# A change to a kernel

A Trainium2 kernel in raw Bass. Each change is traced through the code before it is run; then its result is given, and at the end why.

## The inputs

From the reference program:

~~~python
D_MODEL = 1024
BATCH = 1
SEQ = 1024
DEPTH = 2
GRID_W = 64
CTX_LEN = 256
HEAD_DIM = 64
ROPE_THETA = 10000.0
EPS = 1e-6
ATTN_SCALE = HEAD_DIM ** -0.5
Q_BLOCK = 128
ATT_WIDTH = D_MODEL // 2
ATT_HEADS = ATT_WIDTH // HEAD_DIM
ATT_KV_HEADS = ATT_HEADS // 4
ATT_GROUP = ATT_HEADS // ATT_KV_HEADS
ATT_KV_WIDTH = ATT_KV_HEADS * HEAD_DIM
POOL_WINDOWS = (2, 4, 8, 16)
POOL_WIDTH = D_MODEL // 4
POOL_GROUP_DIM = POOL_WIDTH // len(POOL_WINDOWS)
NA_WIDTH = D_MODEL // 4
NA_HEADS = NA_WIDTH // HEAD_DIM
NA_KH_MAX = 8
NA_KW = 16
MIX_WIDTH = ATT_WIDTH + POOL_WIDTH + NA_WIDTH
IN_SPLITS = (ATT_WIDTH, ATT_KV_WIDTH, ATT_KV_WIDTH, ATT_WIDTH,
             POOL_WIDTH, POOL_WIDTH,
             NA_WIDTH, NA_WIDTH, NA_WIDTH, NA_WIDTH)
IN_OFFSETS = tuple(int(o) for o in np.cumsum((0,) + IN_SPLITS))
IN_WIDTH = IN_OFFSETS[-1]
SPLIT_POINTS = IN_OFFSETS[1:-1]
DEPTH_2 = 1
CHUNK = 64
PLE_DIM = 256
FOX_HEADS = 8
FOX_HEAD_DIM = 64
RWKV_HEADS = 8
DECAY_LORA = 64
def setup_inputs(seed=0):
    out = dict(first_inputs(seed))
    for name, value in second_inputs(seed + 1).items():
        if name != "x":
            out[name + "_2"] = value
    return out
def setup_inputs(seed=0):
    import zlib
    import numpy as np
    out = dict(_drawn_inputs(seed))
    spreads = {}
    factors = {'att_q_gain': 8.0,
     'att_k_gain': 8.0,
     'pool_scale': 3.705,
     'na_q_gain': 8.0,
     'na_k_gain': 8.0,
     'na_rpb': 8.0,
     'k_k_2': 3.84,
     'gn_g_2': 4.255,
     'gn_b_2': 22.029,
     'g_ple_2': 200.0,
     'g_ffn_2': 3.304,
     'conv_b_2': 3.218,
     'p_2': 8.0,
     'w_ple_gate_2': 8.0,
     'w_ple_up_2': 8.0}
    for name, (base, spread) in spreads.items():
        noise = np.random.default_rng([zlib.crc32(name.encode()), seed]).standard_normal(out[name].shape)
        drawn = base * np.exp(spread * noise) if base else spread * noise
        out[name] = __import__('jax').numpy.asarray(drawn.astype(out[name].dtype))
    for name, factor in factors.items():
        out[name] = (out[name] * factor).astype(out[name].dtype)
    return out
~~~

## The kernel

This version passes the check below. Parts that the changes do not touch are left out, as marked.

~~~python
from contextlib import ExitStack
import concourse.bass as bass
import numpy as np
from concourse import mybir
ACT = mybir.ActivationFunctionType
ALU = mybir.AluOpType
AX_X = mybir.AxisListType.X
F32 = mybir.dt.float32
F32R = mybir.dt.float32r
P = 128
D = 1024
KD = D // P
# ... lines 13 to 18 left out
DEPTH = 2
BANK = 512
# ... lines 21 to 25 left out
NA_HEADS = 4
NA_SLOTS = 16
RPB_ROW = 2 * GRID_W - 1
# ... lines 29 to 41 left out
def constants():
# ... lines 43 to 74 left out
    while m < CHUNK:
        lower = (i // (2 * m) == tt // (2 * m)) & (i // m % 2 == 0) & (tt // m % 2 == 1)
        levels.append(lower.astype(np.float32))
# ... lines 78 to 104 left out
class Program:
# ... lines 106 to 116 left out
    def sem(self, name):
        self.names += 1
        self.semaphores.append(self.nc.alloc_semaphore(f"{name}_{self.names}"))
# ... lines 120 to 146 left out
def stream_weights(sp, tile_of, w, n):
    first = tile_of(0, 0)
    sp.dma_start(w.raw[:, 0, :w.half], first[:, :w.half]).then_inc(w.half_loaded, 16)
    sp.dma_start(w.raw[:, 0, w.half:], first[:, w.half:]).then_inc(w.loaded[0], 16)
# ... lines 151 to 158 left out
def part_first(nc, dve, w):
# ... lines 160 to 162 left out
    for j, (b, ks, loaded, parted) in enumerate(pieces):
# ... lines 164 to 207 left out
MAIN = [(0, BANK), (BANK, BANK)]
# ... lines 209 to 277 left out
def gemm_residual(pg, w_of, n, rhs, x, parts, nk, store=None):
    nc = pg.nc
    chunks = BOTH if len(parts) == 2 else MAIN
    with ExitStack() as st:
        w = Weights(pg, st, nk)
        acc_ready, acc_free, stored = pg.sem("acc_ready"), pg.sem("acc_free"), pg.sem("stored")
        with nc.Block() as block:
# ... lines 285 to 294 left out
            def _(dve):
                part_first(nc, dve, w)
                dve.sem_inc(acc_free, 2)
                with dve.Fori(0, n // 2) as i:
                    for b in range(2):
                        dve.wait_ge(acc_ready, 2 * i + b + 3)
                        for c0, cn, scale in parts:
                            tile = flat(x[:, bass.ds(2 * i + b, 1), c0:c0 + cn])
                            s = 1.0 if scale is None else scale(2 * i + b)
                            up = nc.vector.scalar_tensor_tensor(tile, pg.acc[:, b, c0:c0 + cn], s, tile,
                                                                ALU.mult, ALU.add)
# ... lines 306 to 314 left out
def feature_norm(pg, cn, x, h, width, parts, x_dram=None, loads=()):
    nc = pg.nc
    chunks = [c for c in BOTH if c[0] < width]
    with ExitStack() as st:
# ... lines 319 to 332 left out
        with nc.Block() as block:
            @block.sync
            def _(sp):
                for k, here in enumerate(x_loaded):
# ... lines 337 to 371 left out
            def _(dve):
                for k in range(1, KD):
# ... lines 374 to 376 left out
                    nc.vector.tensor_tensor(total[:], total[:], sq[:, k % 2], ALU.add).then_inc(sq_used, 1)
# ... lines 378 to 390 left out
                def part(k):
                    dve.wait_ge(rounded, len(parts) * (k + 1))
                    for c0, cw, a, shift in parts:
                        cols = slice(c0, c0 + cw)
                        nc.vector.scalar_tensor_tensor(lo[:, k, cols], u[:, k % 2, cols], 0.0 if shift is None else shift(k),
                                                       full(hi[:, k, cols]), ALU.add, ALU.subtract).then_inc(parted, 1)
# ... lines 397 to 416 left out
def part_tiles(pg, tiles, dst, loads=()):
# ... lines 418 to 421 left out
    with nc.Block() as block:
# ... lines 423 to 429 left out
        def _(act):
            for k, tile in enumerate(tiles):
                nc.scalar.copy(hi[:, k, 0:tile.shape[-1]], tile).then_inc(rounded, 1)
        @block.vector
        def _(dve):
            for k, tile in enumerate(tiles):
# ... lines 436 to 439 left out
def head_norm(pg, cn, jobs, width, rope):
# ... lines 441 to 444 left out
    with ExitStack() as st:
# ... lines 446 to 454 left out
        with nc.Block() as block:
# ... lines 456 to 460 left out
            def _(act):
                for j, (z, gain) in enumerate(jobs):
# ... lines 463 to 468 left out
            def _(pe):
# ... lines 470 to 486 left out
                for j, (z, gain) in enumerate(jobs):
# ... lines 488 to 491 left out
                        if j >= 1:
                            pe.wait_ge(rot_used, j)
                        for c in range(2):
                            mm = nc.tensor.matmul(pg.aux[:, c, :], cn["rot"][:], z[:, c * BANK:(c + 1) * BANK],
                                                  start=True, stop=True)
                        mm.then_inc(rot_ready, 1)
            @block.vector
            def _(dve):
                dve.wait_ge(rms_ready, 1)
                nc.vector.reciprocal(rstd[:], rstd[:]).then_inc(inverted, 1)
                def scale(j):
                    z, gain = jobs[j]
                    dve.wait_ge(spread_ready, j + 1)
                    nc.vector.scalar_tensor_tensor(z[:, 0:width], z[:, 0:width], gain, pg.acc[:, j % 2, 0:width],
                                                   ALU.mult, ALU.mult).then_inc(normed, 1)
                def turn(j):
                    z, gain = jobs[j]
                    dve.wait_ge(rot_ready, j + 1)
                    if j >= 1:
                        dve.wait_ge(done, j)
                    nc.vector.tensor_tensor(turned[:], flat(pg.aux[:]), cn["sin"][:], ALU.mult).then_inc(rot_used, 1)
                    dve.wait_ge(rot_used, j + 1)
                    dve.wait_ge(level_ready, j + 1)
                    nc.vector.tensor_tensor(z[:, 0:SEQ], level[:], turned[:], ALU.add).then_inc(done, 1)
                scale(0)
                for j in range(n):
                    if j + 1 < n:
                        scale(j + 1)
                    if rope:
                        turn(j)
                dve.wait_ge(normed, n)
                if rope:
                    dve.wait_ge(done, n)
            if rope:
                @block.gpsimd
                def _(pool):
                    for j, (z, gain) in enumerate(jobs):
                        pool.wait_ge(normed, j + 1)
                        if j >= 1:
                            pool.wait_ge(done, j)
                        nc.gpsimd.tensor_tensor(level[:], z[:, 0:SEQ], cn["cos"][:], ALU.mult).then_inc(level_ready, 1)
def to_token_major(pg, cn, groups):
    nc = pg.nc
    turned, copied = pg.sem("turned"), pg.sem("copied")
    with nc.Block() as block:
        @block.tensor
        def _(pe):
            for g, (tiles, dst) in enumerate(groups):
                if g >= 2:
                    pe.wait_ge(copied, g - 1)
                for j, tile in enumerate(tiles):
                    mm = nc.tensor.transpose(pg.aux[:, g % 2, j * P:(j + 1) * P], tile, cn["ident"][:])
                mm.then_inc(turned, 1)
        @block.vector
        def _(dve):
            for g, (tiles, dst) in enumerate(groups):
                dve.wait_ge(turned, g + 1)
                nc.vector.tensor_copy(dst, pg.aux[:, g % 2, 0:len(tiles) * P].rearrange("p (a n) -> p a n", n=P)).then_inc(copied, 1)
class Pair:
    def __init__(self, q, maxima, blocks, v, k=None, keys=None, bias=None):
        self.q, self.k, self.keys, self.maxima, self.blocks, self.v, self.bias = q, k, keys, maxima, blocks, v, bias
def pair_attention(pg, cn, pairs, q_cols, totals, ring, beside=None, mask=None):
    nc = pg.nc
    n = len(pairs)
    own_keys = pairs[0].k is not None
    lag = 2
    exps, blocks, first_exp = [], [], []
    for p, pair in enumerate(pairs):
        first_exp.append(len(exps))
        for q0, qn, tiles in pair.blocks:
            blocks.append((len(exps), len(exps) + len(tiles) - 1, p, q0, qn))
            for i, (t, skip, masked) in enumerate(tiles):
                exps.append((p, len(blocks) - 1, i, t, q0, qn, skip, masked))
    last_of = {blocks[b][1]: b for b in range(len(blocks))}
    pieces = []
    first_piece, rows_before = [], []
    for b, (first, last, p, q0, qn) in enumerate(blocks):
        first_piece.append(len(pieces))
        for qb in range(q0, q0 + qn, P):
            for i, (c0, cw, further) in enumerate(pairs[p].maxima[qb // P]):
# ... lines 572 to 578 stand in the diff
        at = min(at - 1, 2 * first - 3)
        tasks.setdefault(at, []).insert(0, ("row", b))
# ... lines 581 to 604 stand in the diff
        if beside is not None and qn == BANK and i in (6, 7):
            if i == 7:
                dve_adds[e], pool_adds[e] = "pair", "beside"
        elif i > 0:
            pool_adds[e] = "pair" if whole and i == 1 else "more"
        elif not whole:
            pool_adds[e] = "copy"
        pool_before.append(len(pool_adds))
        dve_before.append(len(dve_adds))
    def read_through(e, adds, before):
        return before[e + 2] if adds.get(e + 1) == "pair" else before[e + 1]
    with ExitStack() as st:
        qs, q2 = (pg.sbuf(st, k, [P, 2, 2, q_cols], F32R) for k in ("q_both_parts", "q_and_shift"))
        if own_keys:
            ks, k2 = (pg.sbuf(st, k, [P, 2, 2, SEQ], F32R) for k in ("k_twice", "k_rest_and_one"))
        probs = pg.sbuf(st, "probs", [P, ring, 2, BANK])
        most = max(len(m) for pair in pairs for m in pair.maxima)
        part_max = pg.sbuf(st, "part_max", [P, 2, 4, 2, most])
        neg_max = pg.sbuf(st, "neg_max", [P, 2, 4, 2], F32R)
        inverse = pg.sbuf(st, "inverse", [P, BANK])
        cleared, q_rounded, q_parted = pg.sem("cleared"), pg.sem("q_rounded"), pg.sem("q_parted")
        k_rounded, k_parted = pg.sem("k_rounded"), pg.sem("k_parted")
        max_scored, max_done, max_joined = pg.sem("max_scored"), pg.sem("max_done"), pg.sem("max_joined")
        row_made, row_copied = pg.sem("row_made"), pg.sem("row_copied")
        scored, exp_done, added = pg.sem("scored"), pg.sem("exp_done"), pg.sem("added")
        pool_added, dve_added = pg.sem("pool_added"), pg.sem("dve_added")
        out_copied, summed, inverted = pg.sem("out_copied"), pg.sem("summed"), pg.sem("inverted")
        spread, divided = pg.sem("spread"), pg.sem("divided")
        per_exp = 2 if pairs[0].bias else 1
        halves = (slice(0, HD), slice(HD, P))
        def keys(p, hh):
            return (ks[:, p % 2, hh, :], k2[:, p % 2, hh, :]) if own_keys else pairs[p].keys
        score_slots = (pg.acc[:, 0, 0:2 * BANK], pg.acc[:, 1, BANK:3 * BANK])
        outs = (pg.acc[:, 0, 2 * BANK:3 * BANK], pg.acc[:, 1, 0:BANK])
        def score_tile(e):
            p, blk, i, t, q0, qn, skip, masked = exps[e]
            return score_slots[e % 2].rearrange("p (h n) -> p h n", h=2)[:, :, skip:qn]
        with nc.Block() as block:
            @block.tensor
            def _(pe):
                def maximum(m):
                    b, qb, i, c0, cw, further = pieces[m]
                    p = blocks[b][2]
                    if m == first_piece[b]:
                        pe.wait_ge(q_rounded, 4 * p + 4)
                        if own_keys:
                            pe.wait_ge(k_rounded, 4 * p + 4)
                        if b >= 1:
                            pe.wait_ge(row_copied, b)
                    if m >= 1:
                        pe.wait_ge(max_done, m)
                    for hh in range(2):
                        mm = nc.tensor.matmul(pg.aux[:, hh, 0:cw], qs[halves[hh], p % 2, hh, qb:qb + P],
                                              keys(p, hh)[0][halves[hh], c0:c0 + cw], start=True, stop=not further)
                    for hh in range(2):
                        for j, (lhs, rhs, f0) in enumerate(further):
                            mm = nc.tensor.matmul(pg.aux[:, hh, f0:f0 + rhs.shape[-1]], lhs(hh), rhs, start=False,
                                                  stop=j == len(further) - 1)
                    mm.then_inc(max_scored, 1)
                def row(b):
                    first, last, p, q0, qn = blocks[b]
                    pe.wait_ge(max_joined, b + 1)
                    for j in range(qn // P):
                        for hh in range(2):
                            mm = nc.tensor.matmul(pg.aux[0:1, hh, j * P:(j + 1) * P],
                                                  neg_max[:, b % 2, j, hh:hh + 1], cn["ident_r"][:], start=True, stop=True)
                    mm.then_inc(row_made, 1)
                def scores(e):
                    p, blk, i, t, q0, qn, skip, masked = exps[e]
                    if e == 0:
                        pe.wait_ge(cleared, 3 if own_keys else 1)
                    if e == first_exp[p]:
                        pe.wait_ge(q_parted, 2 * p + 2)
                        if own_keys:
                            pe.wait_ge(k_parted, 2 * p + 2)
                    if i == 0:
                        pe.wait_ge(row_copied, blk + 1)
                    if e >= 2:
                        pe.wait_ge(exp_done, per_exp * (e - 1))
                    at, cols, tile = slice(t * P, (t + 1) * P), slice(q0 + skip, q0 + qn), score_tile(e)
                    for hh in range(2):
                        twice, rest = keys(p, hh)
                        nc.tensor.matmul(tile[:, hh], twice[:, at], qs[:, p % 2, hh, cols], start=True, stop=False)
                        mm = nc.tensor.matmul(tile[:, hh], rest[:, at], q2[:, p % 2, hh, cols], start=False, stop=not masked)
# ... lines 689 to 691 left out
                def values(e):
                    p, blk, i, t, q0, qn, skip, masked = exps[e]
# ... lines 694 to 696 left out
                    for hh in range(2):
                        mm = nc.tensor.matmul(outs[blk % 2][halves[hh], skip:qn], pairs[p].v(t, hh), probs[:, e % ring, hh, skip:qn],
                                              start=i == 0, stop=e == blocks[blk][1])
                    mm.then_inc(added, 1)
                def sums(blk):
                    first, last, p, q0, qn = blocks[blk]
                    pe.wait_ge(out_copied, blk + 1)
                    pe.wait_ge(pool_added, pool_before[last + 1])
                    for hh in range(2):
                        mm = nc.tensor.matmul(outs[blk % 2][halves[hh], 0:qn], pg.ones[:].to_broadcast([P, HD]),
                                              totals[blk % 2][:, hh, 0:qn], start=True, stop=True)
                    mm.then_inc(summed, 1)
                for kind, j, *i in order:
# ... lines 710 to 720 left out
            def _(act):
# ... lines 722 to 731 left out
                def copy_row(b):
                    first, last, p, q0, qn = blocks[b]
# ... lines 734 to 736 left out
                    nc.scalar.copy(q2[HD:HD + 1, p % 2, :, q0:q0 + qn], pg.aux[0:1, :, 0:qn]).then_inc(row_copied, 1)
                def copy_out(blk):
                    first, last, p, q0, qn = blocks[blk]
                    act.wait_ge(added, last + 1)
                    nc.scalar.copy(pairs[p].q[:, q0:q0 + qn], outs[blk % 2][:, 0:qn]).then_inc(out_copied, 1)
                for kind, j, *i in order:
# ... lines 743 to 748 left out
                    elif kind == "scores":
                        p, blk, _, t, q0, qn, skip, masked = exps[j]
# ... lines 751 to 757 left out
                        if pairs[p].bias:
                            for hh in range(2):
                                nc.scalar.activation(probs[:, j % ring, hh, skip:qn], score_tile(j)[:, hh], ACT.Exp,
                                                     bias=pairs[p].bias(t, hh)).then_inc(exp_done, 1)
                        else:
                            nc.scalar.activation(probs[:, j % ring, :, skip:qn], score_tile(j), ACT.Exp).then_inc(exp_done, 1)
            @block.vector
            def _(dve):
# ... lines 766 to 772 left out
                def maximum(m):
                    b, qb, i, c0, cw, further = pieces[m]
                    first, last, p, q0, qn = blocks[b]
                    j, count = (qb - q0) // P, len(pairs[p].maxima[qb // P])
# ... lines 777 to 781 left out
                    if i == count - 1 and j == qn // P - 1:
# ... lines 783 to 785 left out
                def add(e):
                    dve.wait_ge(exp_done, per_exp * (e + 1))
                    if dve_before[e]:
                        former = max(d for d in dve_adds if d < e)
                        dve.wait_ge(pool_added, pool_before[former + 1])
                    nc.vector.tensor_tensor(beside, probs[:, (e - 1) % ring], probs[:, e % ring], ALU.add).then_inc(dve_added, 1)
                def invert(blk, piece):
                    first, last, p, q0, qn = blocks[blk]
                    cols = slice(piece * qn // 4, (piece + 1) * qn // 4)
                    dve.wait_ge(summed, blk + 1)
                    if piece == 0 and blk >= 1:
                        dve.wait_ge(divided, blk)
                    nc.vector.reciprocal(inverse[:, cols], outs[blk % 2][:, cols]).then_inc(inverted, 1)
                    if piece == 3:
                        dve.wait_ge(inverted, 4 * blk + 4)
                        out = pairs[p].q[:, q0:q0 + qn]
                        nc.vector.tensor_tensor(out, out, inverse[:, 0:qn], ALU.mult).then_inc(divided, 1)
                for kind, j, *i in order:
# ... lines 804 to 808 left out
                    elif kind == "invert":
                        invert(j, *i)
                    elif kind == "scores" and j - 1 in dve_adds:
                        add(j - 1)
                dve.wait_ge(divided, len(blocks))
            @block.gpsimd
            def _(pool):
# ... lines 816 to 820 left out
                for e in sorted(pool_adds):
                    p, blk, i, t, q0, qn, skip, masked = exps[e]
                    total, cols = totals[blk % 2], slice(skip, qn)
# ... lines 824 to 829 left out
                    if pool_adds[e] == "copy":
                        add = nc.gpsimd.tensor_copy(total[:, :, cols], probs[:, e % ring, :, cols])
                    elif pool_adds[e] == "pair":
                        add = nc.gpsimd.tensor_tensor(total[:, :, cols], probs[:, (e - 1) % ring, :, cols], probs[:, e % ring, :, cols], ALU.add)
                    elif pool_adds[e] == "beside":
                        pool.wait_ge(dve_added, dve_before[e + 1])
                        add = nc.gpsimd.tensor_tensor(total, total, beside, ALU.add)
                    else:
                        add = nc.gpsimd.tensor_tensor(total[:, :, cols], total[:, :, cols], probs[:, e % ring, :, cols], ALU.add)
                    add.then_inc(pool_added, 1)
# ... lines 840 to 861 left out
def attention(pg, cn, units, groups, cols, tiles, span):
# ... lines 863 to 865 left out
    for g, (u0, count, dst) in enumerate(groups):
        for u in range(u0, u0 + count):
            group_of[u], slot_of[u] = g, u - u0
    for u in range(n):
        first_turn.append(first_turn[-1] + (len(units[u][3]) + 3) // 4)
    with ExitStack() as st:
# ... lines 872 to 881 left out
        with nc.Block() as block:
            @block.tensor
            def _(pe):
                def score_piece(u, i):
# ... lines 886 to 889 left out
                    for j, (lhs, rhs) in enumerate(products):
# ... lines 891 to 905 left out
                def values(g):
                    u0, count, dst = groups[g]
                    last = u0 + count - 1
                    pe.wait_ge(turn_copied, first_turn[last + 1])
# ... lines 910 to 912 left out
                    for j in range(most):
                        s0 = min(s for s in range(count) if len(units[u0 + s][3]) > j)
                        mm = nc.tensor.matmul(value[0:HD, s0 * P:count * P], units[last][3][j],
# ... lines 916 to 929 left out
            def _(dve):
# ... lines 931 to 940 left out
                def invert(u):
                    dve.wait_ge(exp_done, u + 1)
                    nc.vector.reciprocal(inv_sums[:, u % 2:u % 2 + 1], sums[:, u % 2:u % 2 + 1]).then_inc(inv_ready, 1)
                def maximum(u):
                    _, width, biases, _ = units[u]
                    dve.wait_ge(scores_ready, u + 1)
                    for c0, cw, bias in biases:
                        s = pg.acc[:, u % 2, c0:c0 + cw]
                        step.done(nc.vector.tensor_tensor(s, s, bias, ALU.add))
                    nc.vector.tensor_reduce(neg_max[:, u % 2:u % 2 + 1], pg.acc[:, u % 2, 0:width], AX_X, ALU.max,
                                            negate=True).then_inc(max_ready, 1)
                for u in range(n + 2):
                    v = u - 2
                    if 0 <= u - 1 < n:
                        invert(u - 1)
# ... lines 956 to 983 left out
class Modulation:
# ... lines 985 to 1034 left out
    def vector(self, dve):
# ... lines 1036 to 1039 left out
        step.done(nc.vector.tensor_tensor(mod[:], self.pg.aux[:, 0, 0:2 * n].rearrange("p (m s) -> p m s", s=2),
                                          self.bias[:].unsqueeze(2).to_broadcast([P, n, 2]), ALU.add))
        for s, g in enumerate(self.gains):
            step.done(nc.vector.tensor_scalar(g[:], mod[:, KD:2 * KD, s], 1.0, None, ALU.add))
# ... lines 1044 to 1064 left out
def pooling(pg, l, z, out, parts, modulation_in):
# ... lines 1066 to 1068 left out
    with ExitStack() as st:
# ... lines 1070 to 1076 left out
        with nc.Block() as block:
# ... lines 1078 to 1095 left out
            def _(dve):
# ... lines 1097 to 1100 left out
                for s0, n in parts:
# ... lines 1102 to 1104 left out
                    for tile in range(2):
                        src, dst = pad
                        step.done(nc.vector.tensor_copy(src[:, tile, POOL_PAD:POOL_PAD + n], z[:, tile, s0:s0 + n]))
                        for level in range(2 * tile + 2):
# ... lines 1109 to 1113 left out
                            step.done(nc.vector.tensor_tensor(dst[half, tile, lo:hi], src[half, tile, lo - back:hi - back],
                                                              src[half, tile, lo + ahead:hi + ahead], ALU.add))
# ... lines 1116 to 1140 left out
def na_bias(pg, l, table, inner):
# ... lines 1142 to 1144 left out
    with ExitStack() as st:
# ... lines 1146 to 1152 left out
        with nc.Block() as block:
            @block.sync
            def _(sp):
# ... lines 1156 to 1158 left out
                for h in range(NA_HEADS):
                    if h >= 2:
                        sp.wait_ge(flipped, h - 1)
                    for a in range(2):
                        first = (l * NA_HEADS + h) * 15 * RPB_ROW
                        src = bass.AP(rpb.tensor, first, [[1, GRID_W], [RPB_ROW, 15], [1, GRID_W]])
# ... lines 1165 to 1177 left out
            def _(dve):
# ... lines 1179 to 1181 left out
                step.done(nc.vector.tensor_scalar(fill[:], mask[:], -1.0, -NEG, ALU.add, ALU.mult))
                for h in range(NA_HEADS):
# ... lines 1184 to 1188 left out
                    step.done(nc.vector.tensor_tensor(table[:, h], table[:, h], across(fill), ALU.add))
# ... lines 1190 to 1193 left out
def first_block(pg, cn, x_dram):
    nc, I = pg.nc, pg.ins
    with ExitStack() as both:
# ... lines 1197 to 1208 left out
        for l in range(DEPTH):
            last = l == DEPTH - 1
            with ExitStack() as end:
                with ExitStack() as mix:
                    mixed = mixers(pg, cn, l, h, mix, lambda st: None if last else
                                   Modulation(pg, cn, st, l + 1, mods[l + 1], gain_x, gain_c))
                    xT = pg.sbuf(end, "xT", [P, KD, TOK])
                    part_tiles(pg, mixed, h, [(xT[:, :, 0:SEQ], x_dram if l else I["x"]), (xT[:, :, SEQ:TOK], I["ctx"])][:1 if last else 2])
                mod = mods[l]
                parts = [(0, SEQ, lambda t: mod[:, bass.ds(t + 2 * KD, 1), 0])]
                if not last:
                    parts.append((SEQ, CTX, lambda t: mod[:, bass.ds(t + 2 * KD, 1), 1]))
                gemm_residual(pg, weight_tiles(I["w_out"][l]), KD, h, xT, parts, KD, store=x_dram)
                if not last:
                    norm_in(l + 1, xT)
            pg.end_section()
def mixers(pg, cn, l, feats, st, next_modulation):
    nc, I = pg.nc, pg.ins
    last = l == DEPTH - 1
    out_chunks = MAIN if last else BOTH
    q_ctx = 0 if last else CTX // P
    w_in = I["w_in"][l]
    mix = pg.sbuf(st, "mix", [P, 6, TOK], side="right")
    with ExitStack() as att:
# ... lines 1233 to 1235 left out
        with ExitStack() as prep:
            gains = pg.sbuf(prep, "gains", [P, 2])
            cos, sin = pg.sbuf(prep, "cos", [P, SEQ]), pg.sbuf(prep, "sin", [P, SEQ])
            gemm_store(pg, weight_tiles(w_in, 0), 6, feats, mix, BOTH, loads=[(gains[h * HD:(h + 1) * HD, i:i + 1], I[g][l])
                       for h in range(2) for i, g in enumerate(("att_q_gain", "att_k_gain"))]
# ... lines 1241 to 1249 left out
        def query_pair(p):
            kv = p // 2
            maxima = [[(c0, min(428, TOK - c0), []) for c0 in range(0, TOK, 428)] for qb in range(SEQ // P)] + [[(SEQ, CTX, [])] for qb in range(q_ctx)]
            blocks = [(q0, BANK, [(t, 0, False) for t in range(n_tiles)]) for q0, _ in MAIN]
            if q_ctx:
                blocks.append((SEQ, CTX, [(t, 0, False) for t in range(SEQ // P, n_tiles)]))
            return Pair(mix[:, p, 0:SEQ + q_ctx * P], maxima, blocks, lambda t, hh: v_tok[:, t, kv * HD:(kv + 1) * HD],
# ... lines 1257 to 1260 left out
    with ExitStack() as po:
        z = pg.sbuf(po, "z", [P, 2, TOK])
        gemm_store(pg, weight_tiles(w_in, 1280), 2, feats, z, out_chunks)
        pooling(pg, l, z, mix[:, 4:6], [(0, SEQ)] if last else [(0, SEQ), (SEQ, CTX)], next_modulation)
# ... lines 1265 to 1267 left out
    with ExitStack() as na:
        v_tok = pg.sbuf(na, "v_tok", [P, TOK // P, 2 * P])
        z = pg.sbuf(na, "z", [P, 6, TOK])
        with ExitStack() as prep:
            gains = pg.sbuf(prep, "gains", [P, 2])
            gemm_store(pg, weight_tiles(w_in, 1792), 6, feats, z, BOTH, loads=[(gains[h * HD:(h + 1) * HD, i:i + 1], I[g][l])
                       for h in range(2) for i, g in enumerate(("na_q_gain", "na_k_gain"))])
# ... lines 1275 to 1283 left out
        for h in range(NA_HEADS):
            lo, kt = h % 2 * HD, 2 + h // 2
            for qb in range(SEQ // P + q_ctx):
# ... lines 1287 to 1290 left out
                if qb >= SEQ // P:
                    units.append(([(0, CTX, [(q, k_of(SEQ, CTX))])], CTX, [], ctx_v))
                elif 2 <= qb < 6:
                    k0 = (qb - 2) * P
                    units.append(([(0, BANK, [(q, k_of(k0, BANK))]), (BANK, P, [(q, k_of(k0 + BANK, P))]),
# ... lines 1296 to 1299 left out
                else:
                    k0 = 0 if qb < 2 else SEQ - BANK
                    s0 = {0: 7, 1: 5, 6: 3, 7: 1}[qb]
                    units.append(([(0, BANK, [(q, k_of(k0, BANK))]), (BANK, CTX, [(q, k_of(SEQ, CTX))])], BANK + CTX,
                                  [(0, BANK, table[:, h, s0:s0 + 8].rearrange("p a n -> p (a n)"))],
                                  [v_of(k0 // P + t) for t in range(4)] + ctx_v))
                groups.append((len(units) - 1, 1, na_mix[lo:lo + HD, h // 2, qb * P:(qb + 1) * P]))
        attention(pg, cn, units, groups, BANK + P + CTX, 7, 1)
    gemm_gate(pg, weight_tiles(w_in, 2560), 2, feats, na_mix, 0, out_chunks)
    width = SEQ if last else TOK
    return [m[:, t, 0:width] for m in (mix, na_mix) for t in range(m.shape[1])]
def gemm_gated_residual(pg, w_of, n, rhs, y, x, store):
    nc = pg.nc
    with ExitStack() as st:
# ... lines 1314 to 1317 left out
        with nc.Block() as block:
# ... lines 1319 to 1339 left out
            def _(dve):
                part_first(nc, dve, w)
                dve.sem_inc(added, 2)
                with dve.Fori(0, n // 2) as i:
                    for b in range(2):
# ... lines 1345 to 1349 left out
                        nc.vector.tensor_tensor(tile, tile, gate[:, b], ALU.add).then_inc(added, 1)
def gemm_shift(pg, w_of, n, rhs, z, mu):
    nc = pg.nc
    with ExitStack() as st:
# ... lines 1354 to 1358 left out
        with nc.Block() as block:
# ... lines 1360 to 1377 left out
            def _(dve):
# ... lines 1379 to 1383 left out
                with dve.Fori(0, n // 2) as i:
                    for b in range(2):
# ... lines 1386 to 1388 left out
                        nc.vector.scalar_tensor_tensor(flat(z[:, bass.ds(2 * i + b, 1), :]), diff[:, b],
                                                       mu[:, bass.ds(2 * i + b, 1)], raw[:, b, 1:],
                                                       ALU.mult, ALU.add).then_inc(raw_used, 1)
# ... lines 1392 to 1423 left out
def gemm_merge(pg, w_fox, w_rwkv, y, gates_dram, merged, x_load):
# ... lines 1425 to 1427 left out
    with ExitStack() as st:
# ... lines 1429 to 1435 left out
        with nc.Block() as block:
# ... lines 1437 to 1460 left out
            def _(dve):
# ... lines 1462 to 1464 left out
                with dve.Fori(0, KD) as i:
# ... lines 1466 to 1471 left out
                    nc.vector.tensor_tensor(term[:, 0], term[:, 0], term[:, 1], ALU.add).then_inc(summed, 1)
# ... lines 1473 to 1477 left out
def forget_sums(pg, cn, h, c_parts, minus_c):
    nc, I = pg.nc, pg.ins
    n = FOX_TILES * 2
    with ExitStack() as st:
# ... lines 1482 to 1488 left out
        with nc.Block() as block:
# ... lines 1490 to 1526 left out
            def _(dve):
# ... lines 1528 to 1532 left out
                nc.vector.tensor_tensor_scan(c_sum[:], ones[:], logit[:], 0.0, ALU.mult, ALU.add).then_inc(summed, 1)
                dve.wait_ge(c_rounded, 1)
                step.done(nc.vector.tensor_tensor(c_parts[C_LOW:C_LOW + n], c_sum[:], full(c_parts[0:n]), ALU.subtract))
def forgetting_attention(pg, cn, h, yT):
    nc, I = pg.nc, pg.ins
    n_heads, n_tiles = FOX_TILES * 2, SEQ // P
    with ExitStack() as st:
# ... lines 1540 to 1552 left out
        with ExitStack() as prep:
            gains = pg.sbuf(prep, "gains", [P, 2])
            rows, masks = pg.sbuf(prep, "minus_row", [P, n_heads * P]), pg.sbuf(prep, "causal", [P, 2, P])
            gemm_store(pg, weight_tiles(I["w_fox"], FOX_TILES * P), FOX_TILES, h, k, MAIN,
                       loads=[(gains[h * HD:(h + 1) * HD, i:i + 1], I[g][0])
                              for h in range(2) for i, g in enumerate(("g_qnorm_2", "g_knorm_2"))]
# ... lines 1559 to 1561 left out
            head_norm(pg, cn, [(ap[:, t, :], gains[:, i:i + 1]) for i, ap in enumerate((q, k)) for t in range(FOX_TILES)],
                      SEQ, False)
        total = pg.sbuf(st, "total", [P, 2, BANK])
        def forgetting_pair(p):
            maxima = []
            for qb in range(n_tiles):
                pieces, width = [], (qb + 1) * P
                for c0 in range(0, width, BANK):
                    cw = min(BANK, width - c0)
                    further = [(lambda hh: minus_row[:, (2 * p + hh) * P:(2 * p + hh + 1) * P], c_parts[:, c0:c0 + cw], 0)]
                    if c0 + cw == width:
                        further.append((lambda hh: cn["ident_r"][:], causal[:, 0, :], cw - P))
                    pieces.append((c0, cw, further))
                maxima.append(pieces)
            blocks = [(q0, BANK, [(t, max(0, t * P - q0), t * P >= q0) for t in range((q0 + BANK) // P)]) for q0, _ in MAIN]
            return Pair(q[:, p, :], maxima, blocks, lambda t, hh: v_tok[:, t, (2 * p + hh) * HD:(2 * p + hh + 1) * HD], k=k[:, p, :],
# ... lines 1578 to 1588 left out
def rwkv_prepare(pg, cn, z, cols, a_in, b_in, bonus, end_decay):
    nc, I = pg.nc, pg.ins
    with ExitStack() as st:
        lora = pg.sbuf(st, "lora", [P, R_TILES * P])
        running = pg.sbuf(st, "running", [P, SEQ])
        total, before, inv, cur, prev, kk, sq, rk = (
            pg.sbuf(st, k, [P, SEQ]) for k in ("total", "before", "inv_decay", "decay", "prev_decay", "kk", "sq", "r_k"))
# ... lines 1596 to 1602 left out
        with nc.Block() as block:
# ... lines 1604 to 1664 left out
            def _(dve):
# ... lines 1666 to 1668 left out
                for p in range(R_TILES):
# ... lines 1670 to 1678 left out
                    nc.vector.tensor_tensor_scan(total[:], running[:], sig, 0.0, ALU.mult, ALU.add).then_inc(total_ready, 1)
# ... lines 1680 to 1683 left out
                    step.done(nc.vector.tensor_scalar(sig, rate, -1.0, col("k_a_2"), ALU.add, ALU.mult))
                    step.done(stt(k, sig, 1.0, k, ALU.add, ALU.mult))
# ... lines 1686 to 1710 left out
def rwkv_scan(pg, cn, z, a_in, b_in, end_decay):
# ... lines 1712 to 1718 left out
    at = {s: i for i, s in enumerate(inner_steps)}
    at["g", 0] = at[FIRST]
    outer_steps = [(ci, s) for ci in range(2) for s in range(4)]
    order = [(0, s, None) for s in inner_steps]
    for t in range(n_tiles):
        if t + 1 < n_tiles:
            done = 0
            for i, s in enumerate(inner_steps):
                order.append((t + 1, s, None))
                while done < len(outer_steps) and (done + 1) * Q <= (i + 1) * len(outer_steps):
                    order.append((t, None, outer_steps[done]))
                    done += 1
        else:
            order += [(t, None, s) for s in outer_steps]
    with ExitStack() as st:
# ... lines 1734 to 1761 left out
        with nc.Block() as block:
# ... lines 1763 to 1768 left out
            def _(pe):
                def inner(t, s):
                    q = t * Q + at[s]
# ... lines 1772 to 1778 left out
                    elif s == TURN_BK:
                        for i, src in enumerate((b_in, z[:, R_TILES:2 * R_TILES, :])):
# ... lines 1781 to 1790 left out
                    else:
                        kind, j = s
                        if kind == "g":
                            pe.wait_ge(level_ready, t * LEVELS + j + 1)
                            pe.wait_ge(used, t * Q + (at[FIRST] if j == 1 else at["t", j - 1]) + 1)
                        else:
                            pe.wait_ge(used, t * Q + at["g", j] + 1)
                            if j == 1:
                                pe.wait_ge(start_ready, t + 1)
                            else:
                                pe.wait_ge(used, t * Q + at["tt", j - 1] + 1)
# ... lines 1802 to 1807 left out
                def outer(t, ci, s):
# ... lines 1809 to 1813 left out
                    if s == 0:
                        pe.wait_ge(state_ready, n + 1)
                        pe.wait_ge(used, t * Q + at[TURN_V] + 1)
# ... lines 1817 to 1855 left out
                for t, s_in, s_out in order:
# ... lines 1857 to 1861 left out
            def _(dve):
# ... lines 1863 to 1867 left out
                def inner(t, s):
                    q, b = t * Q + at[s], t % 2
# ... lines 1870 to 1882 left out
                    elif s == FIRST:
                        op = tt(inv[:], heads, across(cn["ident"][:]), ALU.add)
                    elif s[0] == "g":
                        op = nc.vector.tensor_copy(g_sb[:], heads)
                    elif s[0] == "t":
                        op = tt(inv[:], inv[:], heads, ALU.add)
                    else:
                        op = tt(inv_t[:, b], inv_t[:, b], heads, ALU.add)
                    op.then_inc(used, 1)
                def outer(t, ci, s):
                    n = 2 * t + ci
                    if s == 3:
# ... lines 1895 to 1898 left out
                        step.done(tt(state[0:HD, :, 0:HD], state[0:HD, :, 0:HD], sums[0:HD, :, 0:HD], ALU.add))
                        step.done(tt(state[HD:P, :, HD:P], state[HD:P, :, HD:P], sums[HD:P, :, HD:P], ALU.add))
                        tt(state[:], state[:], end_decay[:, :, n:n + 1].to_broadcast([P, R_TILES, P]), ALU.mult).then_inc(state_ready, 1)
                for t, s_in, s_out in order:
# ... lines 1903 to 1907 left out
            def _(act):
                for t, s_in, s_out in order:
# ... lines 1910 to 1926 left out
            def _(pool):
                pool.wait_ge(loaded, 48)
                across = lambda m: m.unsqueeze(1).to_broadcast([P, H, P])
                def level(t, j):
                    n = t * LEVELS + j
                    if n >= 2:
                        pool.wait_ge(made, (n - 2) // LEVELS * Q + at["g", (n - 2) % LEVELS] + 1)
                    nc.gpsimd.tensor_tensor(level_t[:, n % 2], ab_t[:], across(levels[:, j, :]), ALU.mult).then_inc(level_ready, 1)
                for t in range(n_tiles):
                    pool.wait_ge(used, t * Q + at[AB] + 1)
# ... lines 1937 to 1940 left out
                    nc.gpsimd.tensor_tensor(inv_t[:, t % 2], level_t[:, t * LEVELS % 2], across(cn["ident"][:]), ALU.add).then_inc(start_ready, 1)
# ... lines 1942 to 1944 left out
def rwkv_finish(pg, cn, z, cols, y, bonus):
    nc, I = pg.nc, pg.ins
    with ExitStack() as st:
# ... lines 1948 to 1953 left out
        with nc.Block() as block:
# ... lines 1955 to 1991 left out
            def _(dve):
# ... lines 1993 to 1999 left out
                for p in range(R_TILES):
# ... lines 2001 to 2008 left out
                    step.done(stt(bonus[:, p, :], y[:, p, :], col("gn_b_2"), bonus[:, p, :], ALU.add, ALU.add))
# ... lines 2010 to 2012 left out
def feed_forward_up(pg, h, conv, conv_b, t0, n, g):
# ... lines 2014 to 2016 left out
    with ExitStack() as st:
# ... lines 2018 to 2023 left out
        with nc.Block() as block:
# ... lines 2025 to 2047 left out
            def _(dve):
# ... lines 2049 to 2055 left out
                with dve.Fori(0, n) as i:
                    for b in range(2):
# ... lines 2058 to 2061 left out
                        nc.vector.tensor_scalar(u[:, b], raw[:, b, 0:SEQ], col(conv[0]), col(conv_b), ALU.mult, ALU.add).then_inc(conv_done, 1)
                        dve.wait_ge(conv_done, 6 * i + 3 * b + 1)
                        stt(u[:, b], raw[:, b, 1:SEQ + 1], col(conv[1]), u[:, b], ALU.mult, ALU.add).then_inc(conv_done, 1)
                        dve.wait_ge(conv_done, 6 * i + 3 * b + 2)
                        stt(u[:, b], raw[:, b, 2:SEQ + 2], col(conv[2]), u[:, b], ALU.mult, ALU.add).then_inc(conv_done, 1)
# ... lines 2067 to 2218 left out
~~~

## The check

Each version is built for the chip and then run in the instruction-level simulator with its race detector on. The run must end, and the outputs must be finite and agree with the reference within bounds. A version can fail by a data race, a semaphore race, a deadlock, NaN or inf, wrong values, a read of memory that it has not written, or a refusal by the build. The simulator fills memory that was never written with NaN and refuses most reads of bytes that still belong to an earlier tile. The race detector takes semaphore waits and drains, with what follows from them, as order. Queue order serves between TensorE's matmuls and transposes, except in the row-tile case below; on another engine it does not order a compute instruction's write after an earlier compute instruction's read, whatever the distance. It also counts as data races, when nothing orders them, two engines on one PSUM bank and 32-partition quadrant, reads included; two matmuls from different row tiles of one tiling mode into one bank and quadrant; and two Pool instructions in which different Q7 cores both read or both write the same 16 partitions, the cores being counted from each operand's start partition. A wait on an engine's compute instruction covers its earlier compute instructions. Most reads of SBUF or PSUM bytes last written under another tensor's name are refused, padding included.

## Change 1, to the kernel above

~~~diff
--- before.py
+++ after.py
@@ -572,7 +572,14 @@
                 pieces.append((b, qb, i, c0, cw, further))
     first_piece.append(len(pieces))
     n_prep = 8 if own_keys else 4
-    tasks = {}
+    tasks, inverting = {}, set()
+    for b, (first, last, p, q0, qn) in enumerate(blocks):
+        begin = 2 * (last + lag) + 3
+        limit = 2 * (blocks[b + 2][0] + lag) if b + 2 < len(blocks) else begin + 6
+        apart = 2 if begin + 6 <= limit else 1
+        for piece in range(4):
+            tasks.setdefault(begin + apart * piece, []).append(("invert", b, piece))
+            inverting.add(begin + apart * piece)
     at = 2 * len(exps)
     for b in reversed(range(len(blocks))):
         first, last, p, q0, qn = blocks[b]
@@ -581,24 +588,24 @@
         at -= 1
         for m in reversed(range(first_piece[b], first_piece[b + 1])):
             at -= 1
+            while at in inverting:
+                at -= 1
             tasks.setdefault(at, []).insert(0, ("max", m))
         at -= 1
         if first == first_exp[p]:
             for i in reversed(range(n_prep)):
                 tasks.setdefault(at - (n_prep - i), []).insert(0, ("prep", p, i))
     order = [task for at in sorted(tasks) if at < 0 for task in tasks[at]]
-    for e in range(len(exps) + lag + 4):
+    for e in range(len(exps) + lag + 6):
         if e < len(exps):
             order.append(("scores", e))
         order += tasks.get(2 * e, [])
         if 0 <= e - lag < len(exps):
             order.append(("values", e - lag))
-        ending = [b for b in range(len(blocks)) if 0 <= e - lag - blocks[b][1] <= 2]
+        ending = [b for b in range(len(blocks)) if 0 <= e - lag - blocks[b][1] <= 1]
         order += [("out", b) for b in ending if blocks[b][1] + lag == e]
         order += [("sums", b) for b in ending if blocks[b][1] + lag + 1 == e]
-        order += [("invert", b, 2 * (e - lag - 1 - blocks[b][1])) for b in ending if blocks[b][1] + lag < e]
         order += tasks.get(2 * e + 1, [])
-        order += [("invert", b, 2 * (e - lag - 1 - blocks[b][1]) + 1) for b in ending if blocks[b][1] + lag < e]
     pool_adds, dve_adds, pool_before, dve_before = {}, {}, [0], [0]
     for e, (p, blk, i, t, q0, qn, skip, masked) in enumerate(exps):
         whole = exps[blocks[blk][0] + 1][6] == 0
~~~

### Trace

**Step 1. The hunks.**
- Hunk 1: adds the set `inverting` and places every `("invert", b, piece)` in `tasks` at half-slots `begin + apart * piece`. This touches `inverse`, the `outs` banks, and `inverted` / `divided` through the order.
- Hunk 2a: `max` tasks skip half-slots in `inverting`. This touches `part_max`, `pg.aux` and `max_done`, and moves earlier `row` and `prep` tasks.
- Hunk 2b: the loop bound grows from `lag + 4` to `lag + 6`.
- Hunk 2c: `ending` shrinks to `<= 1`, and the two old invert lines go.

No instruction, operand, buffer or wait changes. Only the order of tasks on the engine queues changes.

**Step 2. Half-slot arithmetic.** `tasks[2e]` is taken after `scores(e)` and before `values(e - lag)`. `tasks[2e+1]` is taken after out and sums. With `lag = 2` and last tile L, `begin = 2*(L+2)+3`, which is the odd slot of e = L+3. `sums` for the block is issued where `blocks[b][1] + lag + 1 == e`, the same e and just before the odd slot. So piece 0 follows its own `sums` in the order, and `dve.wait_ge(summed, blk + 1)` has its producer earlier.

**Step 3. Does the loop reach every piece?** For the final block L = N-1, with N = `len(exps)`. `begin + 6 = 2*(N+1)+9 = 2*(N+5)+1`, so e = N+5. The range runs to e = N+7. All four pieces are emitted. Negative slots cannot hold inverts, since `begin` is positive.

**Step 4. Does `ending` lose a needed task?** `out` needs an offset of 0 and `sums` an offset of 1. Both lie in `<= 1`. The dropped offset 2 served only the removed invert lines.

**Step 5. Is `outs` reused by block b+2 before piece 3?** `limit = 2*(blocks[b+2][0] + lag)` is the even slot ahead of the first `values` of b+2. Let n1 be the tile count of block b+1. The first tile of b+2 is L+1+n1, so `limit = begin - 1 + 2*n1`.
- n1 = 10: limit = begin+19, apart 2, and piece 3 comes at begin+6.
- n1 = 2: limit = begin+3, apart 1, and piece 3 comes at begin+3. That equals the limit, and even-slot tasks precede `values`.

The guarding wait of `values` lies in unprinted lines 694 to 696. By order alone, the producer comes first wherever this formula applies and n1 is 2 or more.

**Step 6. Can the shifted maxima pull `prep` too early?** In the first attention a pair with context queries has 10 + 10 + 2 tiles, or 44 half-slots. Its first block has row at 2·first-3 or a little below, then 12 maxima (four query blocks of three pieces) and four preps. The inverts of the previous pair's first block fall near 2·first-19 to 2·first-13, so at most four slots are skipped. `prep` lands roughly 25 slots before 2·first, after the previous pair began at 2·first-44. The second block's maxima start from 2·first+17 and do not push further back. The order max, row, next block's max is kept because `at` only falls. This closes as far as the printed lines go; the waits of `prep` are left out.

**Step 7. Do inverts of neighbouring blocks interleave on VectorE?** `inverse` is one buffer, and `invert` has:

`if piece == 0 and blk >= 1: dve.wait_ge(divided, blk)`

`divided` is raised only in piece 3 of each block, by VectorE itself. So the four pieces of block b must all precede piece 0 of b+1 in the VectorE queue. Now `begin` of b+1 is `begin_b + 2*n1`.
- n1 = 10: the next begins at begin+20 and the last piece is at begin+6. Good.
- n1 = 4: limit is begin+7, apart 2, last piece at begin+6, next at begin+8. Good.
- n1 = 3: limit is begin+5, apart 1, last at begin+3, next at begin+6. Good.
- n1 = 2 with b+2 existing: apart 1, last at begin+3, next at begin+4. Good.

The remaining case is `b + 2 == len(blocks)`. There `limit` is `begin + 6`, so apart is always 2, whatever n1 is.

**Step 8. Is the last block ever short?** In `mixers` at l = 0, `last` is False, since `DEPTH` is 2, and `q_ctx = CTX // P` = 2. `query_pair` then appends `(SEQ, CTX, [(t, 0, False) for t in range(SEQ // P, n_tiles)])` after the two `BANK` blocks. SEQ // P is 8. The line setting `n_tiles` is left out, but keys span `TOK` = SEQ + CTX = 1280, hence 10 tiles, and this block has t = 8, 9: two tiles. Every pair ends with it, so the last block of the call has n1 = 2.

**Step 9. Run that tail.** Let B be the second-to-last block (q0 = 512, last tile N-3) and B+1 the context block (last tile N-1). Let x = 2*(N-3+2)+3 = 2N+1.
- B: apart 2, with pieces at 2N+1, 2N+3, 2N+5 and 2N+7.
- B+1: begin = 2*(N+1)+3 = 2N+5, with pieces at 2N+5, 2N+7, 2N+9 and 2N+11.

Lists are filled by ascending b. Slot 2N+5 (e = N+2) holds `("invert", B, 2)` and then `("invert", B+1, 0)`. Slot 2N+7 holds `("invert", B, 3)` and then `("invert", B+1, 1)`.

VectorE therefore meets invert(B+1, 0) before invert(B, 3). It passes `summed >= B+2`, since `sums(B+1)` is issued at e = N+2 and needs nothing later from VectorE. It then reaches `dve.wait_ge(divided, B + 1)`. `divided` stands at B, because blocks 0 to B-1 have divided. The increment to B+1 comes only from piece 3 of B, which stands behind this wait on the same queue. The Trainium skill's architecture page gives each engine its own instruction stream with one program counter, so nothing overtakes the wait. VectorE stops for ever.

**Step 10. Anything met earlier?** Earlier blocks of the same call follow Step 7's good cases. The old scheme put pieces 0, 1 at e = L+3 and 2, 3 at e = L+4, ahead of B+1's first at e = L+5. The interleaving is therefore new. No operand changed, so a build refusal over operands has no source.

**Step 11. Weighing.** The certain fault is VectorE waiting on its own later increment at the end of the first layer's context-query attention. It holds on every schedule, and no race or bad value precedes it in the printed lines. The forecast is a hang.

Verdict before the run: it deadlocks (chance of passing: 4 in 100).

### Result

The version deadlocked.

~~~text
DeadlockException: Deadlock detected!
simulate(): machine quiescent with 12 timeline(s) still parked — deadlock:
  Core 0: DVE waits for an instruction of its own.
  The program has branches, so an instruction said to be still to come may never run.
  Core 0: DVE is stuck at I-3166 (Reciprocal, kernel.py:805): divided_118 (Sem169) is 10 and must be >= 11. DVE I-3170 (TensorTensor, kernel.py:809) would add 1, but comes 2 instructions after this wait, on the same engine; 1 more instruction would add to it.
  Core 0: ACT is stuck at I-3398 (EventSemaphore, just after kernel.py:748): barrier_Pool_Activation_PE_DVE_SP_release (Sem97) is 0 and must be >= 1. PL I-3407 (EventSemaphore) would add 4, but comes 1 instruction after I-3406, where PL is stuck; 75 more inst
~~~

## Trying a fix

Step 9 found this: `divided_118` is 10 and must reach 11, so B is block 10, and `invert(11, 0)` precedes the piece 3 holding I-3170. ACT merely waits at the barrier. The spacing bound must also cover the second-to-last block, using its successor's end.

~~~diff
--- before.py
+++ after.py
@@ -576,5 +576,5 @@
     for b, (first, last, p, q0, qn) in enumerate(blocks):
         begin = 2 * (last + lag) + 3
-        limit = 2 * (blocks[b + 2][0] + lag) if b + 2 < len(blocks) else begin + 6
+        limit = 2 * (blocks[b + 1][1] + 1 + lag) if b + 1 < len(blocks) else begin + 6
         apart = 2 if begin + 6 <= limit else 1
         for piece in range(4):
~~~

Block b+2 starts one tile after b+1 ends, so existing limits keep their values. For the two-tile tail the limit becomes begin+3: pieces take 2N+1 to 2N+4, before the next block's 2N+5. Those slots follow every maximum, so no `max`, `row` or `prep` moves. The remaining risk is a race or a wait on left-out lines in attention calls that the deadlock kept from running; their traced order looks sound. Chance of passing: 88 in 100.

The patched version passed the check.

The pass confirms that the second-to-last block's bound was the fault, and that no further one stops this check in the later attention calls; the patched version was not run on a chip. The patch cures the order. It gives up the two-slot spacing for the second-to-last block of the first layer's context-query attention. A one-tile block would still start too early, but no printed call has one.

## Why change 1 failed

The four pieces of a block must precede piece 0 of the next on VectorE, because `inverse` is shared. Before the change, they came at e = L+3 and L+4, so a next block of two tiles or more began later. The change dropped that protection where `blocks[b + 2]` is missing. A chip would likely hang too: the Trainium skill's architecture page gives each engine its own instruction stream, and its page "Debugging Trainium Hangs" lists unsatisfiable semaphore waits as a cause of hangs.

The trace in hindsight. Step 9 decided it, resting on Step 8's two-tile last block. Step 6 is false in places, without effect on the outcome. It says that the second block's maxima "do not push further back". For the last pair, skipping 2·first+1 to +5, +7, +9 and +11 puts those twelve maxima between 2·first+15 and 2·first-4, so the first block's row falls to 2·first-6, not 2·first-3. Step 6 also puts the start of those maxima at 2·first+17; for the last pair that slot holds the second block's row, and the maxima start at 2·first+15. Each earlier pair is also pushed by the maxima of the pair after it: the second block's row falls to 2·first+14 in the third pair, +11 in the second and +9 in the first, and the first block's row to 2·first-9, -11 and -6. With four preps, `prep` begins at 2·first-28 in the last pair and as early as 2·first-33 in the second, which is more than "roughly 25 slots" but still after the previous pair began. Steps 5, 6 and 8 leaned on left-out lines (the waits of `values`, the waits and the number of `prep` tasks, and `n_tiles`). The pass of the patched version settles that no further fault in the printed order stops the check.

To carry over. When work on a shared buffer is spread over later queue slots, check that a block's last piece still precedes the next block's first on that queue, including the final block pair, where a bound taken from a later block falls away.
